# A change to a kernel

A Trainium2 kernel in raw Bass. Each change is traced through the code before it is run; then its result is given, and at the end why.

## The inputs

From the reference program:

~~~python
D_MODEL = 1024
BATCH = 1
SEQ = 512
DEPTH = 1
DEC_BATCH = 8
DEC_SEQ = 8
PAST_LEN = 4096
PAGE_SIZE = 128
D_MIX = D_MODEL
DN_HEADS = 4
DN_DK = 128
DN_DV = 128
DN_QK = DN_HEADS * DN_DK
DN_V = DN_HEADS * DN_DV
DN_CONV = 4
DN_CHUNK = 64
QKV_DIM = 2 * DN_QK + DN_V
SG_GROUPS = 4
SG_CH = (D_MIX - DN_V) // SG_GROUPS
SG_WIDTH = SG_GROUPS * SG_CH
SG_CHUNK = 128
P_IN = QKV_DIM + DN_V + 2 * DN_HEADS + 2 * SG_WIDTH
MEM_LEN = 256
MEM_HEADS = 4
MEM_HD = D_MODEL // MEM_HEADS
PEER_HEADS = 8
PEER_NKEYS = 128
PEER_NEXP = PEER_NKEYS * PEER_NKEYS
PEER_DKEY = 128
PEER_TOPK = 16
PEER_BLOCK = 128
EPS = 1e-6
kernel_name = 'hymba_deltanet_sgu_peer_step'
F32 = jnp.float32
~~~

The reference program's inputs, by name, type and shape:

~~~text
x_prompt: float32 [1, 512, 1024]
x_sample: float32 [8, 8, 1024]
state_delta: float32 [1, 8, 4, 128, 128]
state_conv: float32 [1, 8, 3, 1536]
cache_mem_k: float32 [1, 8, 256, 4, 256]
cache_mem_v: float32 [1, 8, 256, 4, 256]
mem_prompt: float32 [1, 256, 1024]
w_in: float32 [1, 1024, 3080]
conv_w: float32 [1, 4, 1536]
a_log: float32 [1, 4]
dt_bias: float32 [1, 4]
o_norm_g: float32 [1, 128]
sg_ln_g: float32 [1, 4, 128]
sg_ln_b: float32 [1, 4, 128]
sg_w: float32 [1, 4, 128, 128]
sg_b: float32 [1, 4, 128]
w_out: float32 [1, 1024, 1024]
norm_mix_g: float32 [1, 1024]
norm_mem_g: float32 [1, 1024]
mem_norm_g: float32 [1, 1024]
w_mq: float32 [1, 1024, 1024]
w_mk: float32 [1, 1024, 1024]
w_mv: float32 [1, 1024, 1024]
w_mo: float32 [1, 1024, 1024]
norm_ffn_g: float32 [1, 1024]
peer_wq: float32 [1, 1024, 1024]
peer_keys: float32 [1, 8, 2, 128, 64]
peer_u: float32 [1, 16384, 1024]
peer_v: float32 [1, 16384, 1024]
final_norm_g: float32 [1024]
~~~

## The kernel

This version passes the check below. Parts that the changes do not touch are left out, as marked.

~~~python
from contextlib import ExitStack
import numpy as np
import concourse.bass as bass
from concourse import mybir
F32 = mybir.dt.float32
F32R = mybir.dt.float32r
U32 = mybir.dt.uint32
ALU = mybir.AluOpType
ACT = mybir.ActivationFunctionType
AX = mybir.AxisListType.X
P = 128
D = 1024
KT = D // P
SEQ = 512
NB = 8
DS = 8
NS = NB * DS
NT = SEQ + NS
HALF = NT // 2
TILES = [(0, 128), (128, 128), (256, 128), (384, 128), (512, 64)]
# ... lines 21 to 23 left out
MEM = 256
# ... lines 25 to 30 left out
C_ID, C_INCL, C_STRICT, C_ONES, C_IOTA, C_LVL = 0, 128, 256, 384, 512, 640
# ... lines 32 to 35 left out
C_COLB = C_ROWB + 8
C_EPS = C_COLB + 512
C_N = C_EPS + 1
G_MIX, G_MEM, G_MEMKV, G_FFN, G_FINAL, G_O, G_N = 0, 8, 16, 24, 32, 40, 41
R_ALOG, R_DT, R_LNG, R_LNB, R_SGB, R_N = 0, 4, 8, 520, 1032, 1544
def constant_table():
# ... lines 42 to 46 left out
    t[:, C_STRICT:C_STRICT + P] = s < c
    t[:, C_ONES:C_ONES + P] = 1
    t[:, C_IOTA:C_IOTA + P] = c
    for l in range(LEVELS):
        b = 1 << l
        t[:, C_LVL + l * P:C_LVL + (l + 1) * P] = (s // (2 * b) == c // (2 * b)) & (s // b % 2 == 0) & (c // b % 2 == 1)
    same = (s // DS == c // DS)[:, :NS]
    t[:, C_INCLS:C_INCLS + NS] = same & (s <= c)[:, :NS]
    t[:, C_STRICTS:C_STRICTS + NS] = same & (s < c)[:, :NS]
    t[:, C_BLKS:C_BLKS + NS] = same
    t[:, C_ROWB:C_ROWB + NB] = s // DS == np.arange(NB)[None, :]
    t[:, C_COLB:C_COLB + NB * NS] = (np.arange(NS)[None, :] // DS == np.arange(NB)[:, None]).reshape(1, -1)
    t[:, C_EPS] = EPS
    return t
def over(ap, axis, n):
    a = ap.unsqueeze(axis)
    shape = list(a.shape)
    shape[axis] = n
    return a.broadcast_to(shape)
def last(ap, n):
    return ap.broadcast_to(list(ap.shape)[:-1] + [n])
class Chain:
    def __init__(self, eng, sem):
        self.eng, self.sem, self.n = eng, sem, 0
    def after(self, ins):
# ... lines 72 to 90 stand in the diff
    chain.after(dve.reciprocal(rstd[:, 0:n], rstd[:, 0:n]))
    for k in range(KT):
        dve.scalar_tensor_tensor(out=out[:, k, 0:n], in0=x[:, k, 0:n], scalar=gains[:, g0 + k:g0 + k + 1],
                                 in1=rstd[:, 0:n], op0=ALU.mult, op1=ALU.mult).then_inc(normed, 1)
def load_ring(sp, ring, w, loaded, products, n_tiles, before=0):
    r = len(loaded)
    for m in range(n_tiles):
        if m >= r:
            sp.wait_ge(products, before + m - r + 1)
        sp.dma_start(ring[:, m % r], w[:, :, m * P:(m + 1) * P]).then_inc(loaded[m % r], 16)
def project(pe, ring, src, ps, n, loaded, products, taken, n_tiles):
    r = len(loaded)
    for m in range(n_tiles):
        pe.wait_ge(loaded[m % r], 16 * (m // r + 1))
        if m >= 4:
            pe.wait_ge(taken, m - 3)
        for k in range(KT):
            for a in range(2):
                mm = pe.matmul(ps[:, 2 * (m % 4) + a, 0:n // 2], ring[:, m % r, k, :],
                               src[:, k, a * n // 2:(a + 1) * n // 2], start=(k == 0), stop=(k == KT - 1))
        mm.then_inc(products, 1)
def pair(ps, m, n):
    s = 2 * (m % 4)
    return ps[:, s:s + 2, 0:n // 2]
def in2(ap):
    return ap.rearrange("p (a n) -> p a n", a=2)
WHOLE = [(0, 0, HALF), (1, HALF, HALF)]
class SplitTiles:
    def __init__(self, nc, ctx, sem, name):
        sb = lambda n, s, dt=F32: ctx.enter_context(nc.sbuf_tensor(name + n, s, dt))
# ... lines 121 to 123 left out
        self.loaded = [sem(f"{name}w_loaded{i}") for i in range(3)]
        self.high, self.low, self.used = sem(name + "w_high"), sem(name + "w_low"), sem(name + "w_used")
    def load(self, sp, m, src):
        if m >= 3:
            sp.wait_ge(self.low, m - 2)
        sp.dma_start(self.raw[:, m % 3], src).then_inc(self.loaded[m % 3], 16)
    def split_high(self, act, m):
        act.wait_ge(self.loaded[m % 3], 16 * (m // 3 + 1))
        if m >= 2:
            act.wait_ge(self.used, m - 1)
        act.copy(self.hi[:, m % 2], self.raw[:, m % 3]).then_inc(self.high, 1)
    def split_low(self, pool, m):
        pool.wait_ge(self.high, m + 1)
        if m >= 2:
            pool.wait_ge(self.used, m - 1)
        pool.tensor_tensor(self.lo[:, m % 2], self.raw[:, m % 3], self.hi[:, m % 2].bitcast(F32), ALU.subtract
                           ).then_inc(self.low, 1)
    def products(self, pe, m, ps, slot, xhi, xlo, chunks=WHOLE):
        pe.wait_ge(self.low, m + 1)
        for k in range(KT):
            for n, (w, x) in enumerate(((self.hi, xhi), (self.hi, xlo), (self.lo, xhi))):
                for bank, c, size in chunks:
                    mm = pe.matmul(ps[:, 2 * slot + bank, 0:size], w[:, m % 2, k, :], x[:, k, c:c + size],
                                   start=(k == 0 and n == 0), stop=(k == KT - 1 and n == 2))
        mm.then_inc(self.used, 1)
def split_input_high(act, x, xhi, ready, high):
    for k in range(KT):
        act.wait_ge(ready, k + 1)
        act.copy(xhi[:, k, :], x[:, k, 0:xhi.shape[2]]).then_inc(high, 1)
def split_input_low(dve, x, xhi, xlo, ready, high, low):
    dve.wait_ge(ready, KT)
    for k in range(KT):
        dve.wait_ge(high, k + 1)
        dve.tensor_tensor(xlo[:, k, :], x[:, k, 0:xhi.shape[2]], xhi[:, k, :].bitcast(F32), ALU.subtract
                          ).then_inc(low, 1)
def mixer_inputs(nc, io, sem, hT, cst, gains, rows, ps, cT, zT, vv, gate):
    with ExitStack() as ctx:
        def sb(name, shape, dt=F32):
            return ctx.enter_context(nc.sbuf_tensor("in_" + name, shape, dt))
        nT = sb("nT", [P, KT, NT])
        nhi = sb("nhi", [P, KT, NT], F32R)
        nlo = sb("nlo", [P, KT, NT], F32R)
        rstd = sb("rstd", [P, 2, NT])
# ... lines 167 to 174 left out
        tiles = SplitTiles(nc, ctx, sem, "in_")
        h_loaded, loaded = sem("in_h_loaded"), sem("in_loaded")
        squares, sums, roots, normed = sem("in_squares"), sem("in_sums"), sem("in_roots"), sem("in_normed")
        high, low = sem("in_high"), sem("in_low")
        made, taken = sem("in_made"), sem("in_taken")
# ... lines 180 to 184 left out
        dve_seq, act_seq, stored, zeroed = sem("in_dve_seq"), sem("in_act_seq"), sem("in_stored"), sem("in_zeroed")
# ... lines 186 to 197 left out
        ident = cst[:, C_ID:C_ID + P]
        block = ctx.enter_context(nc.Block())
# ... lines 200 to 220 left out
        def _(pool):
            for m in range(len(COLS)):
                tiles.split_low(pool, m)
# ... lines 224 to 377 left out
def mixer_core(nc, io, sem, cst, gains, rows, ps, cT, zT, vv, gate):
    NTILE = len(TILES)
    with ExitStack() as ctx:
        def sb(name, shape, dt=F32):
            return ctx.enter_context(nc.sbuf_tensor("dl_" + name, shape, dt))
# ... lines 383 to 398 left out
        X = sb("X", [P, 2, H, P])
# ... lines 400 to 405 left out
        rstd = sb("rstd", [P, 2, NT])
# ... lines 407 to 419 left out
        dve_seq, act_seq, stored = sem("dl_dve_seq"), sem("dl_act_seq"), sem("dl_stored")
# ... lines 421 to 426 left out
        ident = cst[:, C_ID:C_ID + P]
        block = ctx.enter_context(nc.Block())
# ... lines 429 to 459 left out
        def _(pe):
# ... lines 461 to 522 left out
            for i in range(4):
                t0 = i * P
# ... lines 525 to 586 left out
        def _(act):
# ... lines 588 to 605 left out
            for i in range(5):
                t0, n = TILES[i]
# ... lines 608 to 625 left out
        def _(dve):
# ... lines 627 to 677 left out
            for i in range(4):
                if i:
# ... lines 680 to 682 left out
                    dve.tensor_tensor(R[:, :, :], bv[:, i], t3, ALU.subtract).then_inc(r_ready, 1)
# ... lines 684 to 696 left out
            colb = cst[:, C_COLB:C_COLB + NB * NS].rearrange("p (b t) -> p b t", b=NB)
            for h in range(H):
                if h >= 2:
                    dve.wait_ge(ks_done, h - 1)
                dve.tensor_tensor(km[:, h % 2], over(cT[:, 4 + h, SEQ:NT], 1, NB), colb, ALU.mult).then_inc(km_ready, 1)
# ... lines 702 to 704 left out
            dve.tensor_tensor(R[0:NS], bv[0:NS, 4], t3, ALU.subtract).then_inc(r_ready, 1)
            dve.wait_ge(vn_ready, 5)
            for h in range(H):
                if h >= 2:
                    dve.wait_ge(ss_mm, h - 1)
                dve.tensor_tensor(vm[:, h % 2], over(vn[0:NS, 0, h], 1, NB),
                                  last(cst[0:NS, C_ROWB:C_ROWB + NB].unsqueeze(2), P), ALU.mult).then_inc(vm_ready, 1)
# ... lines 712 to 714 left out
            for h in range(H):
# ... lines 716 to 719 left out
                dve.tensor_tensor(cT[:, 8 + h], cT[:, 8 + h], zT[:, h], ALU.mult).then_inc(o_done, 1)
# ... lines 721 to 727 left out
def mixer_output(nc, io, sem, hT, ps, cT):
    with ExitStack() as ctx:
        ohi = ctx.enter_context(nc.sbuf_tensor("ou_ohi", [P, KT, NT], F32R))
        olo = ctx.enter_context(nc.sbuf_tensor("ou_olo", [P, KT, NT], F32R))
        tiles = SplitTiles(nc, ctx, sem, "ou_")
        high, low, added = sem("ou_high"), sem("ou_low"), sem("ou_added")
        w = io["w_out"].rearrange("(k p) c -> p k c", p=P)
        block = ctx.enter_context(nc.Block())
        @block.sync
        def _(sp):
            for m in range(KT):
                tiles.load(sp, m, w[:, :, m * P:(m + 1) * P])
        @block.gpsimd
        def _(pool):
            for m in range(KT):
                tiles.split_low(pool, m)
        @block.scalar
        def _(act):
            for k in range(KT):
                act.copy(ohi[:, k, :], cT[:, 8 + k, :]).then_inc(high, 1)
                if k == 3:
                    tiles.split_high(act, 0)
            for m in range(1, KT):
                tiles.split_high(act, m)
        @block.tensor
        def _(pe):
            pe.wait_ge(low, KT)
            for m in range(KT):
                if m >= 4:
                    pe.wait_ge(added, m - 3)
                tiles.products(pe, m, ps, m % 4, ohi, olo)
        @block.vector
        def _(dve):
            for k in range(KT):
                dve.wait_ge(high, k + 1)
                dve.tensor_tensor(olo[:, k, :], cT[:, 8 + k, :], ohi[:, k, :].bitcast(F32), ALU.subtract
                                  ).then_inc(low, 1)
            for m in range(KT):
                dve.wait_ge(tiles.used, m + 1)
                dve.tensor_tensor(in2(hT[:, m]), in2(hT[:, m]), pair(ps, m, NT), ALU.add).then_inc(added, 1)
# ... lines 768 to 890 stand in the diff
                for j in range(8):
                    h, m = j // 2, j % 2
                    mm = pe.transpose(ps[:, 2 + j // 4, (j % 4) * P:(j % 4) * P + n],
# ... lines 894 to 920 stand in the diff
                    score(i)
                if 1 <= i <= len(TILES):
# ... lines 923 to 957 stand in the diff
                if i >= 2:
# ... lines 959 to 969 stand in the diff
                    act.wait_ge(maxed, i + 1)
                    if i >= 2:
                        act.wait_ge(turned, i - 1)
                    for h in range(4):
                        ins = act.activation(prob[0:n, i % 2, h, :], ps[0:n, h // 2, (h % 2) * MEM:(h % 2 + 1) * MEM],
                                             ACT.Exp, bias=small[0:n, i % 2, 1, h:h + 1], scale=SCALE,
                                             accum_out=small[0:n, i % 2, 2, h:h + 1])
                    ins.then_inc(exped, 1)
# ... lines 978 to 1009 stand in the diff
        def sb(name, shape, dt=F32):
            return ctx.enter_context(nc.sbuf_tensor("ps_" + name, shape, dt))
        nT = sb("nT", [P, KT, NT])
        qT = sb("qT", [P, KT, NT])
        rstd = sb("rstd", [P, NT])
        ring = sb("ring", [P, 4, KT, P])
        kbd = sb("kbd", [P, PH, 2 * NKEY])
        squares, sums, roots, normed = sem("ps_squares"), sem("ps_sums"), sem("ps_roots"), sem("ps_normed")
        loaded = [sem(f"ps_loaded{i}") for i in range(4)]
        products, taken = sem("ps_products"), sem("ps_taken")
        keys_zero, keys_loaded = sem("ps_keys_zero"), sem("ps_keys_loaded")
        score_mm, score_out, high, dve_seq, zeroed = (sem("ps_score_mm"), sem("ps_score_out"), sem("ps_high"),
                                                      sem("ps_dve_seq"), sem("ps_zeroed"))
        block = ctx.enter_context(nc.Block())
        @block.sync
        def _(sp):
            sp.wait_ge(keys_zero, 1)
            sp.dma_start(kbd[0:64, :, 0:NKEY], io["keysT"][0:64]).then_inc(keys_loaded, 16)
            sp.dma_start(kbd[64:P, :, NKEY:2 * NKEY], io["keysT"][64:P]).then_inc(keys_loaded, 16)
            load_ring(sp, ring, io["peer_wq"].rearrange("(k p) c -> p k c", p=P), loaded, products, KT)
        @block.gpsimd
        def _(pool):
            pool.memset(kbd[:, :, :], 0.0).then_inc(keys_zero, 1)
            pool.memset(scores_sb[:, 4], 0.0).then_inc(zeroed, 1)
        @block.tensor
        def _(pe):
            norm_sums(pe, cst, nT, ps, NT, squares, sums)
            pe.wait_ge(normed, KT)
            project(pe, ring, nT, ps, NT, loaded, products, taken, KT)
            pe.wait_ge(taken, KT)
            pe.wait_ge(keys_loaded, 32)
            for c in range(2 * len(TILES)):
                t0, n = TILES[c // 2]
                if c >= 4:
                    pe.wait_ge(score_out, c - 3)
                for x in range(4):
                    h = 4 * (c % 2) + x
                    mm = pe.matmul(ps[0:n, 2 * (c % 4) + x // 2, (x % 2) * 256:(x % 2 + 1) * 256],
                                   qT[:, h, t0:t0 + n], kbd[:, h, :], start=True, stop=True)
                mm.then_inc(score_mm, 1)
        @block.scalar
        def _(act):
            norm_squares(act, hT, nT, squares)
            norm_root(act, cst, ps, NT, rstd, sums, roots)
            for k in range(KT):
                act.wait_ge(normed, k + 1)
                act.copy(xhi[:, k, :], nT[:, k, :]).then_inc(high, 1)
            for m in range(KT):
                act.wait_ge(products, m + 1)
                act.copy(in2(qT[:, m]), pair(ps, m, NT)).then_inc(taken, 1)
# ... lines 1060 to 1066 left out
        def _(dve):
            chain = Chain(dve, dve_seq)
            norm_scale(dve, chain, gains, G_FFN, hT, NT, rstd, nT, roots, normed)
            dve.wait_ge(normed, KT)
            for k in range(KT):
                dve.wait_ge(high, k + 1)
                dve.tensor_tensor(xlo[:, k, :], nT[:, k, :], xhi[:, k, :].bitcast(F32), ALU.subtract)
class ExpertLoop:
    def __init__(self, nc, ctx, sem, name, io, j0, count, ps, xhi, xlo):
        sb = lambda n, s, dt=F32: ctx.enter_context(nc.sbuf_tensor(name + n, s, dt))
# ... lines 1077 to 1081 left out
        self.high, self.low, self.products, self.gelus = (sem(name + "high"), sem(name + "low"),
                                                          sem(name + "products"), sem(name + "gelus"))
        self.h_stored = [sem(f"{name}h_stored{i}") for i in range(2)]
        self.io, self.j0, self.count, self.ps, self.x = io, j0, count, ps, (xhi, xlo)
    def load(self, sp, j, slot):
        sp.dma_start(self.u[:, slot], self.io["uT"][self.j0 + j]).then_inc(self.u_loaded[slot], 16)
# ... lines 1088 to 1090 left out
    def sync_step(self, sp, g, first=False, last=False):
# ... lines 1092 to 1148 left out
def peer_select(nc, io, sem, cst, ps, xhi, xlo, scores_sb, picks, drops):
    COUNT = 56
    with ExitStack() as ctx:
        def sb(name, shape, dt=F32):
            return ctx.enter_context(nc.sbuf_tensor("se_" + name, shape, dt))
# ... lines 1154 to 1160 left out
        top = sb("top", [P, PH, TOPK])
# ... lines 1162 to 1166 left out
        block = ctx.enter_context(nc.Block())
        @block.sync
        def _(sp):
            for j in range(3):
                loop.load(sp, j, j)
            loop.run(sp, lambda g, first=False, last=False: loop.sync_step(sp, g, first, last))
            loop.finish_sync(sp)
        @block.scalar
        def _(act):
            loop.scalar_high(act, 0, 0, 0, False)
            def step(g, first=False, last=False):
                for b in range(4):
                    loop.scalar_tile(act, g, b, first, last)
            loop.run(act, step)
        @block.gpsimd
        def _(pool):
            loop.run(pool, lambda g, first=False, last=False: loop.pool_step(pool, g, first))
        @block.tensor
        def _(pe):
            def step(g, first=False, last=False):
                for b in range(4):
                    loop.tensor_tile(pe, g, b, first)
            loop.run(pe, step)
# ... lines 1190 to 1196 left out
                def after(ins, search=False):
                    nonlocal done
                    done += 1
                    ins.then_inc(seq, 1)
                    dve.wait_ge(seq, i * STEPS + done)
                    if search:
                        dve.tensor_copy(idle[:, 0:1], idle[:, 1:2])
# ... lines 1204 to 1250 left out
def peer_spread(nc, io, sem, cst, ps, xhi, xlo, picks, drops):
    COUNT = 72
    with ExitStack() as ctx:
        def sb(name, shape, dt=F32):
            return ctx.enter_context(nc.sbuf_tensor("sp_" + name, shape, dt))
# ... lines 1256 to 1263 left out
        exps, gates, turned, turned_out = sem("sp_exps"), sem("sp_gates"), sem("sp_turned"), sem("sp_turned_out")
# ... lines 1265 to 1267 left out
        ident = cst[:, C_ID:C_ID + P]
        iota = cst[:, C_IOTA:C_IOTA + P]
        block = ctx.enter_context(nc.Block())
# ... lines 1271 to 1307 left out
        def _(pool):
            loop.run(pool, lambda g, first=False, last=False: loop.pool_step(pool, g, first))
# ... lines 1310 to 1369 left out
def peer_output(nc, io, sem, hT, ps):
    GROUPS = NKEY // 4
    with ExitStack() as ctx:
        def sb(name, shape, dt=F32):
            return ctx.enter_context(nc.sbuf_tensor("po_" + name, shape, dt))
# ... lines 1375 to 1386 left out
        products, added = sem("po_products"), sem("po_added")
        block = ctx.enter_context(nc.Block())
# ... lines 1389 to 1396 left out
        def _(sp):
            def load(q, s, waits=True):
                for c in range(2):
                    if waits:
                        sp.wait_ge(v_low, 4 * q - 2 + 2 * c)
                    sp.dma_start(v[:, c], v_dram[:, bass.ds(4 * q + 2 * c, 2), :]).then_inc(v_loaded[c], 16)
# ... lines 1403 to 1498 left out
def final_norm(nc, io, sem, hT, cst, gains, ps):
    with ExitStack() as ctx:
        nT = ctx.enter_context(nc.sbuf_tensor("fn_nT", [P, KT, NT], F32))
        rstd = ctx.enter_context(nc.sbuf_tensor("fn_rstd", [P, NT], F32))
        squares, sums, roots, normed = sem("fn_squares"), sem("fn_sums"), sem("fn_roots"), sem("fn_normed")
        dve_seq, stored = sem("fn_dve_seq"), sem("fn_stored")
        block = ctx.enter_context(nc.Block())
        @block.sync
        def _(sp):
            for k in range(2):
                sp.wait_ge(normed, 4 * k + 4)
                sp.dma_start(io["y"][:, 4 * k:4 * k + 4], nT[:, 4 * k:4 * k + 4]).then_inc(stored, 16)
            sp.wait_ge(stored, 32)
        @block.tensor
        def _(pe):
            norm_sums(pe, cst, nT, ps, NT, squares, sums)
        @block.scalar
        def _(act):
            norm_squares(act, hT, nT, squares)
            norm_root(act, cst, ps, NT, rstd, sums, roots)
        @block.vector
        def _(dve):
            norm_scale(dve, Chain(dve, dve_seq), gains, G_FINAL, hT, NT, rstd, nT, roots, normed)
def build(nc, io):
    with ExitStack() as ctx:
        def sb(name, shape, dt=F32):
            return ctx.enter_context(nc.sbuf_tensor(name, shape, dt))
        held = []
        def sem(name):
            held.append(nc.alloc_semaphore(name=name))
            return held[-1]
# ... lines 1530 to 1533 left out
        ps = ctx.enter_context(nc.psum_tensor("ps", [P, 8, 512], F32))
        hT = sb("hT", [P, KT, NT])
        cst = sb("cst", [P, C_N])
        gains = sb("gains", [P, G_N])
# ... lines 1538 to 1549 left out
        with ExitStack() as peer:
            picks = peer.enter_context(nc.sbuf_tensor("picks", [P, 5, 3, P], F32))
            drops = peer.enter_context(nc.sbuf_tensor("drops", [P, 5, P], F32))
            xhi = peer.enter_context(nc.sbuf_tensor("xhi", [P, KT, NT], F32R))
            xlo = peer.enter_context(nc.sbuf_tensor("xlo", [P, KT, NT], F32R))
            with ExitStack() as select:
                scores_sb = select.enter_context(nc.sbuf_tensor("scores", [P, 5, 16, NKEY], F32))
# ... lines 1557 to 1596 left out
def make(nc, x):
    arrays = layouts(x)
    io = {n: nc.dram_tensor("in_" + n, list(a.shape), F32, kind="ExternalInput").ap() for n, a in arrays.items()}
    io |= {n: nc.dram_tensor("out_" + n, list(s), F32, kind="ExternalOutput").ap() for n, s in OUTPUTS.items()}
    io["acts"] = nc.dram_tensor("acts", [NKEY // 4, P, 4, NT], F32, kind="Internal").ap()
    io["gates"] = nc.dram_tensor("gates", [NT // 32, P, P, 32], F32, kind="Internal").ap()
# ... lines 1603 to 1624 left out
~~~

## The check

Each version is built for the chip and then run in the instruction-level simulator with its race detector on. The run must end, and the outputs must be finite and agree with the reference within bounds. A version can fail by a data race, a semaphore race, a deadlock, NaN or inf, wrong values, a read of memory that it has not written, or a refusal by the build. The simulator fills memory that was never written with NaN and refuses most reads of bytes that still belong to an earlier tile.

## Change 1, to the kernel above

~~~diff
--- before.py
+++ after.py
@@ -72,19 +72,19 @@
         self.n += 1
         ins.then_inc(self.sem, 1)
         self.eng.wait_ge(self.sem, self.n)
-def norm_squares(act, x, out, squares, base=0):
+def norm_squares(act, x, out, squares):
     for k in range(KT):
         act.activation(out[:, k, :], x[:, k, :], ACT.Square).then_inc(squares, 1)
-def norm_sums(pe, cst, sq, ps, n, squares, sums):
+def norm_sums(pe, cst, sq, ps, n, squares, sums, bank=0):
     for k in range(KT):
         pe.wait_ge(squares, k + 1)
         for a in range(2):
-            mm = pe.matmul(ps[:, a, 0:n // 2], cst[:, C_ONES:C_ONES + P], sq[:, k, a * n // 2:(a + 1) * n // 2],
+            mm = pe.matmul(ps[:, bank + a, 0:n // 2], cst[:, C_ONES:C_ONES + P], sq[:, k, a * n // 2:(a + 1) * n // 2],
                            start=(k == 0), stop=(k == KT - 1))
     mm.then_inc(sums, 1)
-def norm_root(act, cst, ps, n, rstd, sums, roots):
+def norm_root(act, cst, ps, n, rstd, sums, roots, bank=0):
     act.wait_ge(sums, 1)
-    act.activation(rstd[:, 0:n].rearrange("p (a n) -> p a n", a=2), ps[:, 0:2, 0:n // 2], ACT.Sqrt,
+    act.activation(rstd[:, 0:n].rearrange("p (a n) -> p a n", a=2), ps[:, bank:bank + 2, 0:n // 2], ACT.Sqrt,
                    bias=cst[:, C_EPS:C_EPS + 1], scale=1.0 / D).then_inc(roots, 1)
 def norm_scale(dve, chain, gains, g0, x, n, rstd, out, roots, normed):
     dve.wait_ge(roots, 1)
@@ -768,123 +768,137 @@
 def memory_attention(nc, io, sem, hT, cst, gains, ps):
     SCALE = float(2 * P) ** -0.5
     ident = cst[:, C_ID:C_ID + P]
+    MEMORY = 2 * KT
+    QUERY = 3 * KT
+    RING = 7
+    LAST = len(TILES) - 1
     with ExitStack() as ctx:
         def sb(name, shape, dt=F32):
             return ctx.enter_context(nc.sbuf_tensor("at_" + name, shape, dt))
         memT = sb("memT", [P, KT, MEM])
+        mvT = sb("mvT", [P, KT, MEM])
+        cache = sb("cache", [P, 5, KT, MEM])
+        slots = [cache[:, i] for i in range(5)] + [memT[:, :, :], mvT[:, :, :]]
         mkT = sb("mkT", [P, KT, MEM])
         mv = sb("mv", [P, 2, D])
-        nT = sb("nT", [P, KT, NT])
         qT = sb("qT", [P, KT, NT])
-        rstd = sb("rstd", [P, NT])
-        ring = sb("ring", [P, 4, KT, P])
-        wv = sb("wv", [P, KT, 512])
-        qm = sb("qm", [P, KT, NB, NS])
-        kc = sb("kc", [P, 2, KT, MEM])
-        vc = sb("vc", [P, 2, 2, D])
+        nhi = sb("nhi", [P, KT, NT], F32R)
+        nlo = sb("nlo", [P, KT, NT], F32R)
+        nlo_flat = nlo[:, :, :].rearrange("p k n -> p (k n)")
+        mhi, mlo = (nlo_flat[:, i * KT * MEM:(i + 1) * KT * MEM].rearrange("p (k m) -> p k m", k=KT) for i in range(2))
+        qm = sb("qm", [P, 2, KT, NS])
         prob = sb("prob", [P, 2, 4, MEM])
+        rstd, rstd_m = prob[:, 0].rearrange("p h m -> p (h m)"), prob[:, 1, 0]
         probT = sb("probT", [P, 2, 8, P])
         small = sb("small", [P, 2, 4, 4])
-        mem_loaded = sem("at_mem_loaded")
-        wv_loaded, wv_used = sem("at_wv_loaded"), sem("at_mv_mm")
-        w_loaded = [sem(f"at_w_loaded{i}") for i in range(4)]
+        mixed_s = prob[0:NS, LAST % 2].rearrange("p h m -> p (h m)")
+        tiles = SplitTiles(nc, ctx, sem, "at_")
+        mem_loaded = [sem(f"at_mem_loaded{i}") for i in range(2)]
         squares_m, sums_m, roots_m, normed_m = (sem("at_squares_m"), sem("at_sums_m"), sem("at_roots_m"),
                                                 sem("at_normed_m"))
+        high_m, low_m = sem("at_high_m"), sem("at_low_m")
         squares, sums, roots, normed = sem("at_squares"), sem("at_sums"), sem("at_roots"), sem("at_normed")
-        products, taken, mv_taken = sem("at_products"), sem("at_taken"), sem("at_mv_taken")
-        kc_loaded = [sem(f"at_kc_loaded{i}") for i in range(2)]
-        vc_loaded = [sem(f"at_vc_loaded{i}") for i in range(2)]
-        kc_used, vc_used = sem("at_kc_used"), sem("at_vc_used")
+        high, low = sem("at_high"), sem("at_low")
+        taken, mv_turned, mv_taken = sem("at_taken"), sem("at_mv_turned"), sem("at_mv_taken")
+        cache_loaded = [sem(f"at_cache_loaded{i}") for i in range(RING)]
+        cache_used = sem("at_cache_used")
         scores, maxed, exped, scaled = sem("at_scores"), sem("at_maxed"), sem("at_exped"), sem("at_scaled")
-        turned, turned_out, mixed, mixed_out = (sem("at_turned"), sem("at_turned_out"), sem("at_mixed"),
-                                                sem("at_mixed_out"))
-        qm_ready, added, dve_seq, act_seq, stored = (sem("at_qm_ready"), sem("at_added"), sem("at_dve_seq"),
-                                                     sem("at_act_seq"), sem("at_stored"))
-        wk, wvv, wq, wo = (io[n].rearrange("(k p) c -> p k c", p=P) for n in ("w_mk", "w_mv", "w_mq", "w_mo"))
+        turned, turned_out, mixed = sem("at_turned"), sem("at_turned_out"), sem("at_mixed")
+        sample_out = sem("at_sample_out")
+        mixed_high, mixed_low = sem("at_mixed_high"), sem("at_mixed_low")
+        qm_ready, added, dve_seq, stored = sem("at_qm_ready"), sem("at_added"), sem("at_dve_seq"), sem("at_stored")
+        weights = [io[n].rearrange("(k p) c -> p k c", p=P) for n in ("w_mk", "w_mv", "w_mq", "w_mo")]
         block = ctx.enter_context(nc.Block())
         @block.sync
         def _(sp):
-            sp.dma_start(memT[:, :, :], io["memT"]).then_inc(mem_loaded, 16)
-            for m in range(3 * KT):
-                w = (wk, wq, wo)[m // KT]
-                if m >= 4:
-                    sp.wait_ge(products, m - 3)
-                sp.dma_start(ring[:, m % 4], w[:, :, (m % KT) * P:(m % KT + 1) * P]).then_inc(w_loaded[m % 4], 16)
-                if m == 3:
-                    sp.dma_start(wv[:, :, :], wvv[:, :, 0:512]).then_inc(wv_loaded, 16)
-                    for b in range(2):
-                        sp.dma_start(kc[:, b], io["cacheT"][b]).then_inc(kc_loaded[b], 16)
-                        sp.dma_start(vc[:, b], io["cache_v"][b]).then_inc(vc_loaded[b], 16)
-                if m == 11:
-                    sp.wait_ge(wv_used, 2)
-                    sp.dma_start(wv[:, :, :], wvv[:, :, 512:1024]).then_inc(wv_loaded, 16)
+            def load_tile(m):
+                tiles.load(sp, m, weights[m // KT][:, :, (m % KT) * P:(m % KT + 1) * P])
+            def load_cache(i):
+                if i >= RING:
+                    sp.wait_ge(cache_used, i - RING + 1)
+                elif i == 6:
+                    sp.wait_ge(mv_turned, 4)
+                elif i == 5:
+                    sp.wait_ge(low_m, KT)
+                if i < NB:
+                    dst, src = slots[i % RING], io["cacheT"][i]
+                else:
+                    dst = slots[i % RING].rearrange("p k m -> p (k m)").rearrange("p (m d) -> p m d", m=2)
+                    src = io["cache_v"][i - NB]
+                sp.dma_start(dst, src).then_inc(cache_loaded[i % RING], 16)
+            for k in range(2):
+                sp.dma_start(memT[:, 4 * k:4 * k + 4], io["memT"][:, 4 * k:4 * k + 4]).then_inc(mem_loaded[k], 16)
+            for m in range(QUERY + 3):
+                load_tile(m)
+                if MEMORY + 1 <= m <= MEMORY + 6:
+                    load_cache(m - MEMORY - 1)
+                if m == KT + 4:
                     sp.wait_ge(taken, KT)
                     sp.dma_start(io["mem_k"], mkT[:, :, :]).then_inc(stored, 16)
-                if m == 2 * KT + 3:
-                    for b in range(2, NB):
-                        sp.wait_ge(kc_used, b - 1)
-                        sp.dma_start(kc[:, b % 2], io["cacheT"][b]).then_inc(kc_loaded[b % 2], 16)
-                    for b in range(2, NB):
-                        sp.wait_ge(vc_used, b - 1)
-                        sp.dma_start(vc[:, b % 2], io["cache_v"][b]).then_inc(vc_loaded[b % 2], 16)
-            sp.wait_ge(mv_taken, 4)
-            sp.dma_start(io["mem_v"], mv[:, :, :]).then_inc(stored, 16)
+            for i in range(6, 2 * NB):
+                load_cache(i)
+                if i == 6:
+                    sp.wait_ge(mv_taken, 4)
+                    sp.dma_start(io["mem_v"], mv[:, :, :]).then_inc(stored, 16)
+            for m in range(QUERY + 3, 4 * KT):
+                load_tile(m)
             sp.wait_ge(stored, 32)
+        @block.gpsimd
+        def _(pool):
+            for m in range(4 * KT):
+                tiles.split_low(pool, m)
         @block.tensor
         def _(pe):
-            pe.wait_ge(mem_loaded, 16)
-            norm_sums(pe, cst, mkT, ps, MEM, squares_m, sums_m)
-            pe.wait_ge(normed_m, KT)
-            def products_of(src, n, m0):
-                for m in range(m0, m0 + KT):
-                    pe.wait_ge(w_loaded[m % 4], 16 * (m // 4 + 1))
-                    if m >= 4:
-                        pe.wait_ge(taken, m - 3)
-                    for k in range(KT):
-                        for a in range(2):
-                            mm = pe.matmul(ps[:, 2 * (m % 4) + a, 0:n // 2], ring[:, m % 4, k, :],
-                                           src[:, k, a * n // 2:(a + 1) * n // 2], start=(k == 0), stop=(k == KT - 1))
-                    mm.then_inc(products, 1)
-            products_of(memT, MEM, 0)
-            pe.wait_ge(taken, KT)
-            norm_sums(pe, cst, nT, ps, NT, squares, sums)
-            for a in range(2):
-                pe.wait_ge(wv_loaded, 16 * (a + 1))
-                if a == 1:
-                    pe.wait_ge(normed, KT)
-                    products_of(nT, NT, KT)
-                    pe.wait_ge(taken, 2 * KT)
+            norm_sums(pe, cst, mvT, ps, MEM, squares_m, sums_m)
+            pe.wait_ge(low_m, KT)
+            for m in range(MEMORY):
+                if m >= 4:
+                    pe.wait_ge(taken, m - 3)
+                tiles.products(pe, m, ps, (m % 4) // 2, mhi, mlo, [(m % 2, 0, MEM)])
+                if m == KT:
+                    norm_sums(pe, cst, qT, ps, NT, squares, sums, 4)
+            def turn_values(half, bank):
+                pe.wait_ge(taken, KT + 4 * half + 4)
                 for i in range(2):
-                    for k in range(KT):
-                        mm = pe.matmul(ps[:, 4 + 2 * a + i, 0:512], memT[:, k, i * P:(i + 1) * P], wv[:, k, :],
-                                       start=(k == 0), stop=(k == KT - 1))
-                    mm.then_inc(wv_used, 1)
-                if a == 0:
-                    pe.wait_ge(mv_taken, 2)
-            pe.wait_ge(mv_taken, 4)
+                    for k in range(4):
+                        mm = pe.transpose(ps[:, bank + i, k * P:(k + 1) * P],
+                                          mvT[:, 4 * half + k, i * P:(i + 1) * P], ident)
+                    mm.then_inc(mv_turned, 1)
+            turn_values(0, 6)
+            pe.wait_ge(low, KT)
+            for m in range(MEMORY, QUERY):
+                if m < MEMORY + 2:
+                    pe.wait_ge(taken, 2 * (m - MEMORY) + MEMORY - 2)
+                elif m == MEMORY + 2:
+                    pe.wait_ge(mv_taken, 4)
+                elif m >= MEMORY + 4:
+                    pe.wait_ge(taken, m - 3)
+                tiles.products(pe, m, ps, m % 4, nhi, nlo)
+                if m == MEMORY:
+                    turn_values(1, 4)
+            pe.wait_ge(taken, QUERY)
             def score(i):
                 t0, n = TILES[i]
                 if i:
                     pe.wait_ge(exped, i)
-                if n == P:
+                if i < LAST:
                     for h in range(4):
                         for e in range(2):
                             mm = pe.matmul(ps[:, h // 2, (h % 2) * MEM:(h % 2 + 1) * MEM], qT[:, 2 * h + e, t0:t0 + P],
                                            mkT[:, 2 * h + e, :], start=(e == 0), stop=(e == 1))
-                else:
-                    pe.wait_ge(qm_ready, 1)
-                    for b in range(NB):
-                        pe.wait_ge(kc_loaded[b % 2], 16 * (b // 2 + 1))
-                        for h in range(4):
-                            for e in range(2):
-                                mm = pe.matmul(ps[0:n, h // 2, (h % 2) * MEM:(h % 2 + 1) * MEM], qm[:, 2 * h + e, b],
-                                               kc[:, b % 2, 2 * h + e, :], start=(b == 0 and h % 2 == 0 and e == 0),
-                                               stop=(b == NB - 1 and e == 1), skip_group_check=True)
-                        mm.then_inc(kc_used, 1)
-                    mm = pe.matmul(ps[:, 7, 0:1], ident, ident[:, 0:1], start=True, stop=True)
-                mm.then_inc(scores, 1)
+                    mm.then_inc(scores, 1)
+                    return
+                for b in range(NB):
+                    pe.wait_ge(qm_ready, b + 1)
+                    pe.wait_ge(cache_loaded[b % RING], 16 * (b // RING + 1))
+                    for h in range(4):
+                        for e in range(2):
+                            mm = pe.matmul(ps[0:n, h // 2, (h % 2) * MEM:(h % 2 + 1) * MEM], qm[:, b % 2, 2 * h + e],
+                                           slots[b % RING][:, 2 * h + e, :], start=(b == 0 and h % 2 == 0 and e == 0),
+                                           stop=(b == NB - 1 and e == 1), skip_group_check=True)
+                    mm.then_inc(cache_used, 1)
             def turn(i):
-                t0, n = TILES[i]
+                n = TILES[i][1]
                 pe.wait_ge(scaled, i + 1)
                 if i:
                     pe.wait_ge(turned_out, i)
@@ -894,27 +908,33 @@
                                       prob[0:n, i % 2, h, m * P:(m + 1) * P], ident[0:n, 0:n])
                 mm.then_inc(turned, 1)
             def mix(i):
-                t0, n = TILES[i]
                 pe.wait_ge(turned_out, i + 1)
                 if i:
-                    pe.wait_ge(mixed_out, i)
-                if n == P:
+                    pe.wait_ge(mixed_low, i)
+                if i < LAST:
                     for j in range(8):
                         h = j // 2
                         for m in range(2):
-                            mm = pe.matmul(ps[:, 4 + j // 4, (j % 4) * P:(j % 4) * P + n], mv[:, m, j * P:(j + 1) * P],
-                                           probT[:, i % 2, 2 * h + m, 0:n], start=(m == 0), stop=(m == 1))
-                else:
-                    for b in range(NB):
-                        pe.wait_ge(vc_loaded[b % 2], 16 * (b // 2 + 1))
-                        for j in range(8):
-                            h, c = j // 2, (j % 4) * P + b * DS
-                            for m in range(2):
-                                mm = pe.matmul(ps[:, 4 + j // 4, c:c + DS], vc[:, b % 2, m, j * P:(j + 1) * P],
-                                               probT[:, i % 2, 2 * h + m, b * DS:(b + 1) * DS],
-                                               start=(m == 0), stop=(m == 1))
-                        mm.then_inc(vc_used, 1)
-                    mm = pe.matmul(ps[:, 7, 0:1], ident, ident[:, 0:1], start=True, stop=True)
+                            mm = pe.matmul(ps[:, 4 + j // 4, (j % 4) * P:(j % 4 + 1) * P], mv[:, m, j * P:(j + 1) * P],
+                                           probT[:, i % 2, 2 * h + m, :], start=(m == 0), stop=(m == 1))
+                    mm.then_inc(mixed, 1)
+                    return
+                for b in range(NB):
+                    s = (NB + b) % RING
+                    pe.wait_ge(qm_ready, NB + b + 1)
+                    pe.wait_ge(cache_loaded[s], 16 * ((NB + b) // RING + 1))
+                    vc = slots[s].rearrange("p k m -> p (k m)")
+                    for h in range(4):
+                        for m in range(2):
+                            mm = pe.matmul(ps[0:NS, 4 + h // 2, (h % 2) * 256:(h % 2 + 1) * 256],
+                                           qm[:, b % 2, 2 * h + m], vc[:, m * D + h * 256:m * D + (h + 1) * 256],
+                                           start=(b == 0 and h % 2 == 0 and m == 0), stop=(b == NB - 1 and m == 1),
+                                           skip_group_check=True)
+                    mm.then_inc(cache_used, 1)
+                pe.wait_ge(sample_out, 1)
+                for j in range(8):
+                    mm = pe.transpose(ps[:, 6 + j // 4, (j % 4) * P:(j % 4) * P + NS],
+                                      mixed_s[:, j * P:(j + 1) * P], ident[0:NS, 0:NS])
                 mm.then_inc(mixed, 1)
             for i in range(len(TILES) + 2):
                 if i < len(TILES):
@@ -923,35 +943,37 @@
                     turn(i - 1)
                 if i >= 2:
                     mix(i - 2)
-            pe.wait_ge(mixed_out, len(TILES))
-            for m in range(2 * KT, 3 * KT):
-                pe.wait_ge(w_loaded[m % 4], 16 * (m // 4 + 1))
-                if m >= 2 * KT + 4:
-                    pe.wait_ge(added, m - 2 * KT - 3)
-                for k in range(KT):
-                    for a in range(2):
-                        mm = pe.matmul(ps[:, 2 * (m % 4) + a, 0:HALF], ring[:, m % 4, k, :],
-                                       nT[:, k, a * HALF:(a + 1) * HALF], start=(k == 0), stop=(k == KT - 1))
-                mm.then_inc(products, 1)
+            pe.wait_ge(mixed_low, len(TILES))
+            for m in range(QUERY, 4 * KT):
+                if m >= QUERY + 4:
+                    pe.wait_ge(added, m - QUERY - 3)
+                tiles.products(pe, m, ps, m % 4, nhi, nlo)
         @block.scalar
         def _(act):
-            act.wait_ge(mem_loaded, 16)
-            norm_squares(act, memT, mkT, squares_m)
-            norm_root(act, cst, ps, MEM, rstd, sums_m, roots_m)
-            for m in range(KT):
-                act.wait_ge(products, m + 1)
-                act.copy(in2(mkT[:, m]), pair(ps, m, MEM)).then_inc(taken, 1)
-            norm_squares(act, hT, nT, squares)
-            norm_root(act, cst, ps, NT, rstd, sums, roots)
-            for i in range(2):
-                act.wait_ge(wv_used, i + 1)
-                act.copy(mv[:, i, 0:512], ps[:, 4 + i, :]).then_inc(mv_taken, 1)
-            for m in range(KT):
-                act.wait_ge(products, KT + m + 1)
-                act.copy(in2(qT[:, m]), pair(ps, m, NT)).then_inc(taken, 1)
-            for i in range(2):
-                act.wait_ge(wv_used, 3 + i)
-                act.copy(mv[:, i, 512:1024], ps[:, 6 + i, :]).then_inc(mv_taken, 1)
+            for k in range(KT):
+                act.wait_ge(mem_loaded[k // 4], 16)
+                act.activation(mvT[:, k, :], memT[:, k, :], ACT.Square).then_inc(squares_m, 1)
+            tiles.split_high(act, 0)
+            norm_root(act, cst, ps, MEM, rstd_m, sums_m, roots_m)
+            tiles.split_high(act, 1)
+            split_input_high(act, memT, mhi, normed_m, high_m)
+            for m in range(QUERY):
+                tiles.split_high(act, m + 2)
+                act.wait_ge(tiles.used, m + 1)
+                if m < MEMORY:
+                    dst = mkT if m < KT else mvT
+                    act.copy(dst[:, m % KT], ps[:, m % 4, 0:MEM]).then_inc(taken, 1)
+                else:
+                    act.copy(in2(qT[:, m - MEMORY]), pair(ps, m, NT)).then_inc(taken, 1)
+                if m < KT:
+                    act.activation(qT[:, m, :], hT[:, m, :], ACT.Square).then_inc(squares, 1)
+                elif m < MEMORY:
+                    if m == KT:
+                        norm_root(act, cst, ps, NT, rstd, sums, roots, 4)
+                    elif KT + 2 <= m < KT + 6:
+                        for k in range(2 * (m - KT - 2), 2 * (m - KT - 1)):
+                            act.wait_ge(normed, k + 1)
+                            act.copy(nhi[:, k, :], qT[:, k, :]).then_inc(high, 1)
             def turn_out(i):
                 n = TILES[i][1]
                 act.wait_ge(turned, i + 1)
@@ -959,11 +981,15 @@
                     act.wait_ge(mixed, i - 1)
                 act.copy(probT[:, i % 2, :, 0:n].rearrange("p (a j) n -> p a j n", a=2),
                          ps[:, 2:4, :].rearrange("p a (j n) -> p a j n", j=4)[:, :, :, 0:n]).then_inc(turned_out, 1)
-            def mix_out(i):
+            def mix_high(i):
                 t0, n = TILES[i]
+                bank = 4 if i < LAST else 6
+                if i == LAST:
+                    act.wait_ge(cache_used, 2 * NB)
+                    act.copy(mixed_s.rearrange("p (a n) -> p a n", a=2), ps[0:NS, 4:6, :]).then_inc(sample_out, 1)
                 act.wait_ge(mixed, i + 1)
-                act.copy(nT[:, :, t0:t0 + n].rearrange("p (a j) n -> p a j n", a=2),
-                         ps[:, 4:6, :].rearrange("p a (j n) -> p a j n", j=4)[:, :, :, 0:n]).then_inc(mixed_out, 1)
+                act.copy(nhi[:, :, t0:t0 + n].rearrange("p (a j) n -> p a j n", a=2),
+                         ps[:, bank:bank + 2, :].rearrange("p a (j n) -> p a j n", j=4)[:, :, :, 0:n]).then_inc(mixed_high, 1)
             for i in range(len(TILES) + 2):
                 if i < len(TILES):
                     n = TILES[i][1]
@@ -978,32 +1004,66 @@
                 if 1 <= i <= len(TILES):
                     turn_out(i - 1)
                 if i >= 2:
-                    mix_out(i - 2)
+                    mix_high(i - 2)
+            for m in range(QUERY + 2, 4 * KT):
+                tiles.split_high(act, m)
         @block.vector
         def _(dve):
             chain = Chain(dve, dve_seq)
-            norm_scale(dve, chain, gains, G_MEMKV, memT, MEM, rstd, memT, roots_m, normed_m)
-            dve.wait_ge(normed_m, KT)
-            norm_scale(dve, chain, gains, G_MEM, hT, NT, rstd, nT, roots, normed)
-            dve.wait_ge(taken, 2 * KT)
+            norm_scale(dve, chain, gains, G_MEMKV, memT, MEM, rstd_m, memT, roots_m, normed_m)
+            split_input_low(dve, memT, mhi, mlo, normed_m, high_m, low_m)
+            norm_scale(dve, chain, gains, G_MEM, hT, NT, rstd, qT, roots, normed)
+            def take_values(half, bank):
+                for i in range(2):
+                    dve.wait_ge(mv_turned, 2 * half + i + 1)
+                    dve.tensor_copy(mv[:, i, 512 * half:512 * half + 512], ps[:, bank + i, :]).then_inc(mv_taken, 1)
+            take_values(0, 6)
+            dve.wait_ge(tiles.used, MEMORY)
+            split_input_low(dve, qT, nhi, nlo, normed, high, low)
+            take_values(1, 4)
             colb = cst[:, C_COLB:C_COLB + NB * NS].rearrange("p (b t) -> p b t", b=NB)
-            for k in range(KT):
-                ins = dve.tensor_tensor(qm[:, k], over(qT[:, k, SEQ:NT], 1, NB), colb, ALU.mult)
-            ins.then_inc(qm_ready, 1)
-            for i, (t0, n) in enumerate(TILES):
-                s = small[0:n, i % 2]
-                dve.wait_ge(scores, i + 1)
+            def mask(b, src):
+                dve.tensor_tensor(qm[:, b % 2], src, over(colb[:, b], 1, KT), ALU.mult).then_inc(qm_ready, 1)
+            def mix_low(i):
+                t0, n = TILES[i]
+                bank = 4 if i < LAST else 6
+                dve.wait_ge(mixed_high, i + 1)
+                view = lambda x: x[:, :, t0:t0 + n].rearrange("p (a j) n -> p a j n", a=2)
+                dve.tensor_tensor(view(nlo), ps[:, bank:bank + 2, :].rearrange("p a (j n) -> p a j n", j=4)[:, :, :, 0:n],
+                                  view(nhi).bitcast(F32), ALU.subtract).then_inc(mixed_low, 1)
+            dve.wait_ge(taken, QUERY)
+            for b in range(2):
+                mask(b, qT[:, :, SEQ:NT])
+            for i in range(len(TILES) + 2):
+                if i == LAST:
+                    for b in range(2, NB):
+                        dve.wait_ge(cache_used, b - 1)
+                        mask(b, qT[:, :, SEQ:NT])
+                if i < len(TILES):
+                    n = TILES[i][1]
+                    s = small[0:n, i % 2]
+                    if i < LAST:
+                        dve.wait_ge(scores, i + 1)
+                    else:
+                        dve.wait_ge(cache_used, NB)
+                    if i >= 2:
+                        dve.wait_ge(exped, i - 1)
+                    chain.after(dve.tensor_reduce(s[:, 0, :].rearrange("p (a h) -> p a h", a=2),
+                                                  ps[0:n, 0:2, :].rearrange("p a (h m) -> p a h m", h=2), AX, ALU.max))
+                    dve.tensor_scalar(s[:, 1, :], s[:, 0, :], -SCALE, None, ALU.mult).then_inc(maxed, 1)
+                    dve.wait_ge(exped, i + 1)
+                    chain.after(dve.reciprocal(s[:, 3, :], s[:, 2, :]))
+                    dve.tensor_tensor(prob[0:n, i % 2], prob[0:n, i % 2], last(s[:, 3, :].unsqueeze(2), MEM),
+                                      ALU.mult).then_inc(scaled, 1)
+                if i == LAST + 2:
+                    dve.wait_ge(turned_out, LAST + 1)
+                    for b in range(NB):
+                        dve.wait_ge(cache_used, NB + b - 1)
+                        mask(b, probT[:, LAST % 2, :, 0:NS])
                 if i >= 2:
-                    dve.wait_ge(exped, i - 1)
-                chain.after(dve.tensor_reduce(s[:, 0, :].rearrange("p (a h) -> p a h", a=2),
-                                              ps[0:n, 0:2, :].rearrange("p a (h m) -> p a h m", h=2), AX, ALU.max))
-                dve.tensor_scalar(s[:, 1, :], s[:, 0, :], -SCALE, None, ALU.mult).then_inc(maxed, 1)
-                dve.wait_ge(exped, i + 1)
-                chain.after(dve.reciprocal(s[:, 3, :], s[:, 2, :]))
-                dve.tensor_tensor(prob[0:n, i % 2], prob[0:n, i % 2], last(s[:, 3, :].unsqueeze(2), MEM),
-                                  ALU.mult).then_inc(scaled, 1)
+                    mix_low(i - 2)
             for m in range(KT):
-                dve.wait_ge(products, 2 * KT + m + 1)
+                dve.wait_ge(tiles.used, QUERY + m + 1)
                 dve.tensor_tensor(in2(hT[:, m]), in2(hT[:, m]), pair(ps, m, NT), ALU.add).then_inc(added, 1)
 def peer_scores(nc, io, sem, hT, cst, gains, ps, xhi, xlo, scores_sb):
     with ExitStack() as ctx:
~~~

### Trace

1. Hunks in order.
 - Norm helpers: `base` goes from `norm_squares`. `norm_sums` and `norm_root` gain `bank=0`.
 - Attention buffers: `mvT`, `cache`, `nhi`, `nlo`, a two-slot `qm` and `SplitTiles` replace `nT`, `ring`, `wv`, `kc`, `vc`. `mhi`/`mlo` alias `nlo`; `rstd`, `rstd_m`, `mixed_s` alias `prob`; `memT`, `mvT` are cache slots 5 and 6.
 - Sync: a tile stream and a 16-entry cache ring of 7.
 - Pool: `split_low` for 32 tiles.
 - PE: products on banks 0-3 then pairs, sums on 4-5, turned values on 6-7 and 4-5, sample scores and mix through `qm`, a final transpose on 6-7.
 - Scalar and Vector: matching copies, splits and masks.

2. Space, bytes per partition.
 - memT, mvT, mkT, mv: 32768. cache: 40960. qT, nhi, nlo: 55296. qm: 4096. prob, probT: 16384. small: 128.
 - Tiles, by the indices 3+2+2 at 4096 each: 28672. Sum 178304.
 - hT 18432 and gains 164. cst, with seven 128-wide level masks inferred, has 2249 columns, 8996 bytes. Total 205896, against about 208 KiB.
 - Could `cT` be live too? The old phase used 162176; with those globals and 36864 for a 16-plane cT it would already be over, so it is not. Even a live `rows` (6176) gives 212072. Allocation lines in `build` are left out, but the forms seen fit.

3. Aliases. `nlo` has 4608 elements per partition and mhi+mlo take 4096. DVE overwrites it only after `dve.wait_ge(tiles.used, MEMORY)`, when all 16 products that read mhi/mlo are done. `rstd` is 576 of 1024 in prob slot 0; `exp(0)` overwrites it after Scalar waited `normed` 8, so its readers are finished. `rstd_m` closes by `normed_m` 8 in `split_input_high`.

4. Memory start. Scalar squares memT into mvT, PE sums into banks 0-1, `norm_root` reads them. Could product 0 hit bank 0 during that read? `pe.wait_ge(low_m, KT)` needs mlo, which follows roots_m. Product m writes bank 2*((m%4)//2)+m%2 = m%4; Scalar reads `ps[:, m % 4, 0:MEM]`. m=4 waits taken 1, m=15 waits taken 12. Matched.

5. Tile ring. load(3) waits low 1; `split_high(2)` waits used 1, right after product 0. Scalar trip m issues split m+2 needing used m+1, the count it waits for anyway, so PE always has tile m+1 split. Trip 23 splits tile 25; tiles 26-31 come after attention, starting with used 25, which product 24 gives. No cycle.

6. qT as scratch. Squares go to qT in trips 0-7. PE sums them after product 8 into banks 4-5; Scalar trip 8 copies, then waits sums. DVE scales into qT after roots, hence after the PE reads. Scalar makes nhi in trips 10-13, k pairs 0-1 to 6-7. Does the qT overwrite in trip 16 beat DVE's read for nlo? Trip 16 waits used 17, and product 16 follows `pe.wait_ge(low, KT)`. Ordered.

7. Values. `turn_values(0, 6)` waits taken 12 (mvT 0-3) and precedes PE's low wait, so DVE's `take_values(0, 6)` and then its split can go on. Product 16 waits taken 14 (banks 0, 1 last held m=12, 13), product 17 waits 16. `turn_values(1, 4)` follows product 16; taken 16 also covers the earlier root read of banks 4-5. Product 18 (banks 4-5) waits mv_taken 4; product 20 waits taken 17. DVE reads bank 4 while PE writes 5: different banks. The layout is memory row on the partition, feature 512*half+128k in columns, as mv needs.

8. Cache ring. Load 5 overwrites memT after low_m 8; load 6 overwrites mvT after mv_turned 4. Load 7 waits cache_used 1, slot 0; load 15 waits 9, slot 1. PE waits: b=7 slot 0 at 32; entry 8 slot 1 at 32; entry 13 slot 6 at 32; entry 14 slot 0 at 48; entry 15 slot 1 at 48. Each slot has its own semaphore and its next load follows the last use, so increments from two loads cannot mix. Tile 26 is loaded before this and tile 27 after, and the attention loop needs neither.

9. Sample masks. Scores b=0,1 are masked before the loop, b=2..7 wait cache_used 1..6. In the mix, b=0 waits 7 (slot 0 last read by score 6), b=1 waits 8, b=2 waits 9, b=7 waits 14. PE waits qm_ready 1..16. Shapes: [P,8,64] for both operands. Is DVE stuck at trip 4? PE's score(4) needs exped 4, its cache loads and these masks, and the masks precede the max. Trip 6 masks precede `mix_low(4)`; PE's `mix(4)` needs mixed_low 4, given in trip 5. No cycle.

10. Removed dummy matmuls and the `scores` increment for the last tile: DVE waits `cache_used, NB` on score b=7's last matmul instead. The skill's "PSUM — Partial Sum Buffer" says a start clears the bank's bits on the written quadrants. Here h even, first half-step, b=0 starts; h odd finds clear bits and overwrites, later ones add. That holds for banks 0-1 and for 4-5 in the mix.

11. Mix output. Scalar waits cache_used 16 and copies banks 4-5 rows 0-63 to `mixed_s`. That is prob slot 0, whose last reader, turn(4), was awaited through turned 5. Feature h*256 is flat, so j*128 slices are right. PE waits sample_out and transposes to banks 6-7, columns 0-63 of each 128; `mix_high` and `mix_low` read just those. Banks 6-7 were last read for taken 24. nhi and nlo get all 576 columns before `mixed_low` 5.

12. Ordinary tiles: `mix(i)` waits mixed_low i, which covers Scalar's read and then DVE's read of banks 4-5; the two reads are ordered by mixed_high. DVE's subtraction has one PSUM input and an SBUF output.

13. Output projection: m=24 starts after mixed_low 5, which covers banks 0-7. m=28 waits added 1; DVE waits used 25..32. Stores: mem_k after taken 8, mem_v after mv_taken 4, total 32. Neither source is rewritten.

14. Could the dropped `base` break a caller? The printed callers pass four arguments; others are in left-out lines.

15. Weighing: no fault found. The riskiest new access is the nlo write over mhi/mlo, closed by `dve.wait_ge(tiles.used, MEMORY)`; next are the ring slots over memT and mvT, closed by low_m 8 and mv_turned 4. The remaining doubt is space or semaphore totals in unprinted lines. The forecast is a pass.

Verdict before the run: it passes the check (chance of passing: 88 in 100).

### Result

The version passed the check.

## Why change 1 passed

A near version was refused by the build:

~~~text
AssertionError: ran out of SBUF while allocating tensor at_w_lo (dt.float32r[128, 2, 8, 128]); need 8192B, have 5568B (base=223776, top=229344)
  line 1593, in build: memory_attention(nc, io, sem, hT, cst, gains, ps)
  line 794, in memory_attention: tiles = SplitTiles(nc, ctx, sem, "at_")
  line 123, in __init__: self.lo = sb("w_lo", [P, 2, KT, P], F32R)
  line 120, in <lambda>: sb = lambda n, s, dt=F32: ctx.enter_context(nc.sbuf_tensor(name + n, s, dt))
~~~

From that version to this one (the hunks that bear on the fault; 9 others are left out):

~~~diff
--- before.py
+++ after.py
@@ -776,9 +776,8 @@
         def sb(name, shape, dt=F32):
             return ctx.enter_context(nc.sbuf_tensor("at_" + name, shape, dt))
-        memx = sb("memx", [P, 3, KT, MEM])
-        memT, mhi, mlo = memx[:, 0], memx[:, 1].bitcast(F32R), memx[:, 2].bitcast(F32R)
+        memT = sb("memT", [P, KT, MEM])
         mvT = sb("mvT", [P, KT, MEM])
-        cache = sb("cache", [P, 3, KT, MEM])
-        slots = [cache[:, i] for i in range(3)] + [memx[:, i] for i in range(3)] + [mvT[:, :, :]]
+        cache = sb("cache", [P, 5, KT, MEM])
+        slots = [cache[:, i] for i in range(5)] + [memT[:, :, :], mvT[:, :, :]]
         mkT = sb("mkT", [P, KT, MEM])
         mv = sb("mv", [P, 2, D])
@@ -786,12 +785,14 @@
         nhi = sb("nhi", [P, KT, NT], F32R)
         nlo = sb("nlo", [P, KT, NT], F32R)
-        rstd = sb("rstd", [P, NT])
-        rstd_m = sb("rstd_m", [P, MEM])
+        nlo_flat = nlo[:, :, :].rearrange("p k n -> p (k n)")
+        mhi, mlo = (nlo_flat[:, i * KT * MEM:(i + 1) * KT * MEM].rearrange("p (k m) -> p k m", k=KT) for i in range(2))
         qm = sb("qm", [P, 2, KT, NS])
         prob = sb("prob", [P, 2, 4, MEM])
+        rstd, rstd_m = prob[:, 0].rearrange("p h m -> p (h m)"), prob[:, 1, 0]
         probT = sb("probT", [P, 2, 8, P])
         small = sb("small", [P, 2, 4, 4])
+        mixed_s = prob[0:NS, LAST % 2].rearrange("p h m -> p (h m)")
         tiles = SplitTiles(nc, ctx, sem, "at_")
-        mem_loaded = sem("at_mem_loaded")
+        mem_loaded = [sem(f"at_mem_loaded{i}") for i in range(2)]
         squares_m, sums_m, roots_m, normed_m = (sem("at_squares_m"), sem("at_sums_m"), sem("at_roots_m"),
                                                 sem("at_normed_m"))
~~~

Space was the narrowest margin. The near version stopped at `at_w_lo`, the last printed buffer of `SplitTiles`: 8192 bytes needed, 5568 left, so 2624 short.

In its layout `rstd` (2304 bytes per partition) and `rstd_m` (1024) were separate buffers, 3328 together. The passing version has `rstd, rstd_m = prob[:, 0].rearrange("p h m -> p (h m)"), prob[:, 1, 0]`, which removes exactly those. Base 223776 becomes 220448, and with `at_w_lo` the end is 228640 under top 229344, leaving 704.

The rest nets to zero: `memx` with a three-plane `cache` took 49152 bytes, as do `memT` and the five-plane `cache`. The two split planes now sit inside `nlo`, and `mixed_s` reuses `prob`.

The aliases are safe by order. DVE rewrites `nlo` only after `dve.wait_ge(tiles.used, MEMORY)`. The first exponent into `prob` follows Scalar's `act.wait_ge(normed, k + 1)` up to 8, hence the last read of `rstd`.

The deciding rule is the builder's SBUF limit, from the message.

On a chip. No chip run of this version is shown, and a pass in the simulator leaves that open.

The trace in hindsight. The forecast was right. Steps 2 and 3 decided it: space and the aliases.
Step 2's "Total 205896" is low. The message's base 223776 less the 173440 bytes of the near version's earlier attention buffers leaves 50336. Without 16384 of scratch (likely counted there) that is 33952, not 27592. The gap of 6360 is close to `rows` at 6176, which step 2 allowed for with "212072"; the matching figure is 212256. The message's top, 229344, is 32 bytes under 224 KiB, so 704 bytes remained rather than 920.
Step 2 rested on unprinted tile and `build` allocations and step 14 on unseen callers; the pass settles both doubts for this checker.

To carry over. When a rewrite adds buffers near the SBUF limit, add up every live allocation in bytes, small ones included. For each buffer folded into another, find the wait that puts its last read before the host buffer's next write.
